# A change to a kernel

A Trainium2 kernel in raw Bass. Each change is traced through the code before it is run; then its result is given, and at the end why.

## The inputs

From the reference program:

~~~python
D_MODEL = 2048
BATCH = 1
SEQ = 256
DEPTH = 1
BRANCH_W = D_MODEL // 2
N_BRANCHES = 3
CONV_A_WIDTH = 31
ATT_PATTERNS = ((128, 1), (512, 4), (2048, 16))
ATT_GROUPS = len(ATT_PATTERNS)
ATT_HEADS = 8
ATT_HEAD_DIM = BRANCH_W // ATT_HEADS
ATT_W = ATT_GROUPS * ATT_HEADS * ATT_HEAD_DIM
ATT_BLOCK = 128
CONV_C_WIDTH = 3
OFF_Q = 2 * BRANCH_W
OFF_K = OFF_Q + ATT_W
OFF_V = OFF_K + ATT_W
OFF_C = OFF_V + ATT_W
OFF_G = OFF_C + 3 * BRANCH_W
N_IN = OFF_G + N_BRANCHES * D_MODEL
MOE_EXPERTS = 64
MOE_TOPK = 8
MOE_GROUPS = 8
MOE_TOPK_GROUPS = 4
MOE_FFN = D_MODEL // 8
MOE_SHARED_FFN = MOE_FFN
MOE_ROUTED_SCALE = 2.5
MOE_BLOCK = 128
LN_EPS = 1e-5
NEG_INF = -1e30
kernel_name = "hybrid_gated_conformer_dilated_shortconv_moe"
_drawn_inputs = setup_inputs
def setup_inputs(seed: int = 0) -> dict:
    key = jax.random.key(seed)
    ks = jax.random.split(key, 21)
    L, D, F = DEPTH, D_MODEL, MOE_FFN
    beta = (8.0 * DEPTH) ** -0.25
    def nrm(k, shape, scale):
        return jax.random.normal(k, shape, jnp.float32) * scale
    return {
        "x": nrm(ks[0], (BATCH, SEQ, D), 1.0),
        "w_in": nrm(ks[1], (L, D, N_IN), D ** -0.5),
        "conv_a_w": nrm(ks[2], (L, CONV_A_WIDTH, BRANCH_W), CONV_A_WIDTH ** -0.5),
        "conv_a_b": nrm(ks[3], (L, BRANCH_W), 0.01),
        "ln_a_g": 1.0 + nrm(ks[4], (L, BRANCH_W), 0.01),
        "ln_a_b": nrm(ks[5], (L, BRANCH_W), 0.01),
        "conv_c_w": nrm(ks[6], (L, CONV_C_WIDTH, BRANCH_W), CONV_C_WIDTH ** -0.5),
        "w_branch": nrm(ks[7], (L, N_BRANCHES, BRANCH_W, D), BRANCH_W ** -0.5),
        "w_out": nrm(ks[8], (L, D, D), D ** -0.5 * beta),
        "ln1_g": 1.0 + nrm(ks[9], (L, D), 0.01),
        "ln1_b": nrm(ks[10], (L, D), 0.01),
        "router_w": nrm(ks[11], (L, D, MOE_EXPERTS), D ** -0.5),
        "router_bias": nrm(ks[12], (L, MOE_EXPERTS), 0.01),
        "w_gate": nrm(ks[13], (L, MOE_EXPERTS, D, F), D ** -0.5),
        "w_up": nrm(ks[14], (L, MOE_EXPERTS, D, F), D ** -0.5),
        "w_down": nrm(ks[15], (L, MOE_EXPERTS, F, D), F ** -0.5 * beta),
        "ws_gate": nrm(ks[16], (L, D, MOE_SHARED_FFN), D ** -0.5),
        "ws_up": nrm(ks[17], (L, D, MOE_SHARED_FFN), D ** -0.5),
        "ws_down": nrm(ks[18], (L, MOE_SHARED_FFN, D), MOE_SHARED_FFN ** -0.5 * beta),
        "ln2_g": 1.0 + nrm(ks[19], (L, D), 0.01),
        "ln2_b": nrm(ks[20], (L, D), 0.01),
    }
def setup_inputs(seed=0):
    import zlib
    import numpy as np
    out = dict(_drawn_inputs(seed))
    spreads = {}
    factors = {'conv_a_b': 3.419, 'ln_a_g': 4.488, 'ln_a_b': 10.77, 'ln2_g': 33.893, 'ln2_b': 33.377}
    for name, (base, spread) in spreads.items():
        noise = np.random.default_rng([zlib.crc32(name.encode()), seed]).standard_normal(out[name].shape)
        drawn = base * np.exp(spread * noise) if base else spread * noise
        out[name] = __import__('jax').numpy.asarray(drawn.astype(out[name].dtype))
    for name, factor in factors.items():
        out[name] = (out[name] * factor).astype(out[name].dtype)
    return out
~~~

## The kernel

This version passes the check below. Parts that the changes do not touch are left out, as marked.

~~~python
from contextlib import ExitStack
import concourse.bass as bass
from concourse import mybir
P = 128
F32 = mybir.dt.float32
F32R = mybir.dt.float32r
I32 = mybir.dt.int32
U32 = mybir.dt.uint32
ACT = mybir.ActivationFunctionType
ALU = mybir.AluOpType
AX_X = mybir.AxisListType.X
KB = 1024
# ... lines 13 to 27 left out
NARROW = 32
RING = 6
class Unit:
    def __init__(self, base, length, i, j, sums_before=0):
        self.n = base + length * i + j
        self.ring = j % 4
        self.bank = j % 2
        self.half = j % 2
        self.more = isinstance(i, int) and 4 <= base + length * i + j < 8
        self.raw = (j // 2) % 2 + (2 if self.more else 0)
        self.raw_count = base // 4 + (length // 4) * i + j // 4
        if isinstance(i, int) and base + length * i + j < 8:
            self.raw_count = 1
        self.bank_count = sums_before // 2 + (length // 2) * i + j // 2
        self.first = isinstance(i, int) and base + length * i + j < 4
        self.first_bank = isinstance(i, int) and base + length * i + j < 2
def build(nc, x, w_in, conv_a_w, conv_a_b, ln_a_g, ln_a_b, conv_c_w, w_branch, w_out, ln1_g, ln1_b,
# ... lines 45 to 47 left out
    TOK = x.shape[1]
    TT = TOK // P
    KT = D // P
    C = conv_a_w.shape[2]
    CT = C // P
    TAPS_A = conv_a_w.shape[1]
    TAPS_C = conv_c_w.shape[1]
    HEADS = CT
    ATT_W = N_GROUPS_ATT * C
    OFF_Q = 2 * C
    OFF_C = OFF_Q + 3 * ATT_W
    OFF_G = OFF_C + 3 * C
# ... lines 60 to 66 stand in the diff
    BLOCKS = TOK // SLOTS
    MAX_JOBS = TOK * TOPK // SLOTS
    N_PAR = TAPS_A + 3 + TAPS_C
    HALF = HEADS // 2
    assert TT == 2 and KT == 16 and CT == 8 and FT == 2
    ctx = ExitStack()
    with ctx:
        base0 = -(-nc.sbuf_base // 32) * 32
        def at(name, shape, dt, kb):
            return nc.alloc_sbuf_tensor_at(name, shape, dt, offset=base0 + int(kb * KB))
# ... lines 77 to 135 left out
        ring = [at(f"ring{r}", [P, 2, 2048], F32, 16 * r) for r in range(RING)]
# ... lines 137 to 168 left out
        extra = at("extra", [P, E], F32, 195.75)
        job_ends = at("job_ends", [P, E], F32, 196)
        over_row = at("over_row", [P, E], F32, 196.25)
# ... lines 172 to 185 left out
        hidden = at("hidden", [P, F], F32, 199.5)
        select = at("select", [P, TT, 4 * SLOTS], F32R, 200.5)
        ht = at("ht", [P, FT, 2 * SLOTS], F32, 202.5)
# ... lines 189 to 192 left out
        before = at("before", [P, P], F32, 205.75)
# ... lines 194 to 250 left out
        s_w = [sem(f"s_w{r}") for r in range(RING)]
        s_jobw = [sem(f"s_jobw{r}") for r in range(RING)]
        s_first_down = [sem(f"s_first_down{j}") for j in range(2)]
        s_first_rows = sem("s_first_rows")
        s_unit, s_select, s_gathered, s_xt, s_wmm, s_slotw, s_sig, s_hidden, s_hturned, s_ht = map(sem, (
            "s_unit", "s_select", "s_gathered", "s_xt", "s_wmm", "s_slotw", "s_sig", "s_hidden", "s_hturned", "s_ht"))
# ... lines 257 to 271 left out
        for name, n, length in (("qk0", 6, 4), ("v0", 3, 4), ("aval", CT // 4, 4), ("agate", CT // 4, 4),
                                ("qk1", 6, 4), ("v1", 3, 4), ("cc", CT // 4, 4), ("ch", CT // 4, 4),
                                ("cb", CT // 4, 4), ("gb", 3, 24), ("out", KT // 4, 4)):
            segs.append(seg(name, n, length, units, sums_units))
# ... lines 276 to 308 left out
        def tiles(ring, u, tok):
            if tok:
                return ring[:, u.ring, :].rearrange("p (t c) -> p t c", c=512)
            return ring[:, u.ring, :].rearrange("p (t c) -> p t c", t=KT)
        def is_first_unit(u):
            return isinstance(u.n, int) and u.n == 0
        def in_first_pair(u):
            return isinstance(u.n, int) and u.n < 2
# ... lines 317 to 322 left out
        def stream(eng, per_unit, evacuate, after, evicts_first=()):
            prev = None
            for s in segs:
                def body(i, s=s, prev=prev):
                    for j in range(s["len"]):
                        u = unit_of(s, i, j)
                        late = isinstance(i, int) and i == 0 and (s["name"], j) in evicts_first
                        if not late:
                            per_unit(s["name"], i, j, u)
                        if j >= 3:
                            evacuate(s["name"], i, j - 3, unit_of(s, i, j - 3))
                        elif not (isinstance(i, int) and i == 0):
                            jj = s["len"] + j - 3
                            evacuate(s["name"], i - 1, jj, unit_of(s, i - 1, jj))
                        elif prev is not None:
                            jj = prev["len"] + j - 3
                            evacuate(prev["name"], prev["n"] - 1, jj, unit_of(prev, prev["n"] - 1, jj))
                        if late:
                            per_unit(s["name"], i, j, u)
                        after(s["name"], i, j)
                for i in range(s["n"] if s["unroll"] else s["peel"]):
                    body(i)
                if not s["unroll"]:
                    with eng.Fori(s["peel"], s["n"]) as i:
                        body(i)
                prev = s
        LAST_OUT = KT // 4 - 1
# ... lines 350 to 362 stand in the diff
            return 32 * (unit_number(p, j) // RING + 1)
# ... lines 364 to 374 stand in the diff
            body(0, 0)
# ... lines 376 to 390 stand in the diff
            return 4 * q if isinstance(q, int) and q < 2 else 4 * q + 4
# ... lines 392 to 398 stand in the diff
            if isinstance(p, int) and p in (4, 5):
                return [(0, 32, 0), (32, 64, 0), (64, WIDE, 0), (WIDE, WIDE + NARROW, 1)]
            return [(0, SLOTS, 0), (SLOTS, 2 * SLOTS, 1)]
        def job_count(eng):
            eng.wait_ge(s_jobs, 1)
            return eng.value_load(jobs[0:1, 0:1], min_val=0, max_val=MAX_JOBS)
        def evacuated(eng, name):
            for r in range(2):
                eng.wait_ge(s_ev[r], at_seg[name]["sums"] // 2)
        def for_more_jobs(eng, n_jobs, job, then=None):
            with eng.If(n_jobs > 0):
                with eng.Fori(0, MAX_JOBS // 2) as i:
                    with eng.If(n_jobs > 2 * i):
# ... lines 412 to 414 left out
        def job_tokens(i):
            return 8 * QUADS + 4 * i
# ... lines 417 to 425 left out
        def _(sp):
            for tt in range(TT):
                sp.dma_start(x_rows[:, tt, :], x2[tt * P:(tt + 1) * P, :]).then_inc(s_x[tt], 16)
            def load_parameters():
                row = 0
                for v, k in ((conv_a_w[0, 0:16], 16), (conv_a_w[0, 16:TAPS_A], TAPS_A - 16), (conv_a_b, 1), (ln_a_g, 1),
                             (ln_a_b, 1), (conv_c_w[0], TAPS_C)):
                    sp.dma_start(par_rows[row:row + k, :], v).then_inc(s_par, 16)
                    row += k
            for s in segs:
                def body(i, s=s):
                    for c in range(s["len"] // 2):
                        u = unit_of(s, i, 2 * c)
                        if is_first_unit(u):
                            whole = raw[u.raw][:, :].rearrange("p (t c) -> p t c", t=KT)
                            for h, landed in enumerate((s_raw_first, s_raw[u.raw])):
                                part = slice(h * (KT // 2), (h + 1) * (KT // 2))
                                sp.dma_start(whole[:, part, :], chunk(s["name"], i, c)[:, part, :]).then_inc(landed, 16)
                            continue
                        if not (u.first or u.more):
                            sp.wait_ge(s_lo, u.n - 2)
                        if by_token(s["name"]):
                            dst = raw[u.raw][:, :].rearrange("p (t c) -> p t c", t=CT)
                        else:
                            dst = raw[u.raw][:, :].rearrange("p (t c) -> p t c", t=KT)
                        sp.dma_start(dst, chunk(s["name"], i, c)).then_inc(s_raw[u.raw], 16)
                for i in range(s["peel"]):
                    body(i)
                if s["name"] == "qk0":
                    load_parameters()
                with sp.Fori(s["peel"], s["n"]) as i:
                    body(i)
            for n, v in enumerate((sh_gate_v, sh_up_v)):
                sp.wait_ge(s_lo, units - 2 + 2 * n)
                for a in range(2):
                    sp.dma_start(ring[n][:, a, :], v[0:1, :, a * 2048:(a + 1) * 2048].rearrange("e p m -> (e p) m")
                                 ).then_inc(s_w[n], 16)
            sp.wait_ge(s_mm, units)
            def pair_source(j, e):
                if j < 4:
                    return (gate_v, up_v)[j // 2][e, :, bass.ds(j % 2 * 2048, 2048)]
                return down_v[e, :, bass.ds(j - 4, 1), :].rearrange("e p t c -> e p (t c)")
            def load_whole(j, e, r, landed):
                sp.dma_start(ring[r][:, :, :].rearrange("p a m -> p (a m)"),
                             (gate_v, up_v, down_rows_v)[j // 2][bass.ds(e, 1), :, :].rearrange("e p m -> (e p) m")
                             ).then_inc(landed, 16)
            def load_light(p, experts):
# ... lines 473 to 479 stand in the diff
            def load_quad(q, extra):
                if is_first(q):
                    experts = [E - KNOWN + m for m in range(4)]
                else:
                    experts = [sp.value_load(expert_at[0:1, bass.ds(first_place(q) + m, 1)], min_val=0, max_val=E - 1)
                               for m in range(8 if is_light(q) else 4)]
                for k in range(2):
                    p = 2 * q + k
                    if is_light(q):
                        load_light(p, experts[4 * k:4 * k + 4])
                        continue
                    pair = (experts[k], experts[2 + k]) if is_mixed(q) else (experts[2 * k], experts[2 * k + 1])
                    for j in range(6):
                        if is_first_pair(p) and j >= 4:
                            continue
                        n = j + 2 if is_first_pair(p) else unit_number(p, j)
# ... lines 496 to 502 stand in the diff
                            sp.dma_start(ring[r][:, a, :], pair_source(j, bass.ds(pair[a], 1)).rearrange("e p m -> (e p) m")
                                         ).then_inc(s_w[r], 16)
                        if isinstance(n, int) and n in (RING - 1, RING + 1):
                            f = n // RING
                            if f == 0:
                                sp.wait_ge(s_shifted[1], 1)
                            else:
                                sp.wait_ge(s_hlo, 2)
                            sp.dma_start(first_downs[f][:, :, :], pair_source(4 + f, bass.ds(E - KNOWN, 2)
                                                                              ).rearrange("e p m -> p e m")
                                         ).then_inc(s_first_down[f], 16)
                if is_first(q):
                    sp.wait_ge(s_perm, 1)
            def load_shared_down():
                sp.wait_ge(s_unit, unit_number(2 * QUAD_SHARED, 0) - RING)
                sp.dma_start(ring[0][:, :, :], sh_down_v[0]).then_inc(s_w[0], 16)
            quads(sp, load_quad, load_shared_down)
            def load_job(i):
# ... lines 521 to 528 stand in the diff
            for tt in range(TT):
                for half in range(2):
                    cols = slice(half * (D // 2), (half + 1) * (D // 2))
                    sp.wait_ge(s_out[tt], half + 1)
                    sp.dma_start(out2[tt * P:(tt + 1) * P, cols], acc[:, tt, cols]).then_inc(s_done, 16)
            sp.wait_ge(s_done, 16 * 4)
        @block.gpsimd
        def _(pool):
            pool.memset(ident[:, :], 0.0).then_inc(s_pool, 1)
            pool.memset(ones[:, :], 1.0).then_inc(s_const, 1)
# ... lines 539 to 596 left out
            pool.wait_ge(s_comb, 8 * QUADS)
# ... lines 598 to 600 left out
        def _(act):
# ... lines 602 to 606 left out
            def split(name, i, j, u):
# ... lines 608 to 618 left out
                if not u.first:
# ... lines 620 to 622 left out
            def evacuate(name, i, j, u):
                main = ps_proj[u.bank][:, 0:TOK]
                if name in ("qk0", "qk1"):
                    both = q_k[:, bass.ds(i, 1), j, :]
                    act.wait_ge(s_mm, u.n + 1)
                    nc.scalar.activation(both.rearrange("p a c -> p (a c)"), main, ACT.Copy).then_inc(s_main, 1)
# ... lines 629 to 635 left out
                elif name == "aval":
                    dst = a_pad[:, bass.ds(4 * i + j, 1), TAPS_A - 1:].rearrange("p a c -> p (a c)")
                    if j == 0 and isinstance(i, int):
# ... lines 639 to 644 left out
                elif name == "cc":
                    if j < 3 and isinstance(i, int) and i == 0:
                        act.wait_ge(s_conv, CT * (TAPS_A - 1) + j + 1)
                    elif j == 3 and isinstance(i, int) and i == 0:
# ... lines 649 to 692 left out
            def after(name, i, j):
                first = isinstance(i, int) and i == 0
                if name in ("aval", "cc"):
                    attend(int(name == "cc"), 4 * i + j)
                if name in ("agate", "ch") and first:
                    attend(int(name == "ch"), 8 + j)
                if not first and j == 0 and name == "ch":
                    act.wait_ge(s_acent, 1)
                    nc.scalar.activation(a_sq[:, :, :], branch[:, 0, :, :], ACT.Square).then_inc(s_asq, 1)
                if not first and j == 0 and name == "cb":
                    act.wait_ge(s_avar, 1)
                    nc.scalar.activation(a_rstd[:, :], a_mean[:, :], ACT.Sqrt).then_inc(s_astd, 1)
                if not first and j >= 2 and name == "cb":
# ... lines 706 to 710 left out
                if name == "gb" and j == 3:
                    if first:
# ... lines 713 to 715 left out
                if name == "out" and first and j == 1:
                    for c in range(3):
                        round_merged(c)
                if name == "out" and first and j == 3:
# ... lines 720 to 744 left out
            turn_rows(1)
            for n in (4, 6):
                take_tokens(n)
            act.wait_ge(s_logit, 1)
            nc.scalar.activation(scores[:, :, :], swing[0][:, 0:TT * E].rearrange("p (a e) -> p a e", a=TT),
                                 ACT.Sigmoid).then_inc(s_score, 1)
            round_rows(1)
            def take_gathered(q, first, banks):
                for t in range(first, first + 4):
# ... lines 754 to 761 stand in the diff
                    act.wait_ge(s_hidden, p)
                nc.scalar.activation(gate_sig[:, :], ps_proj[k][:, 0:F], ACT.Silu).then_inc(s_sig, 1)
            def take_hidden(p):
                act.wait_ge(s_hturned, p + 1)
                nc.scalar.activation(ht[:, :, :], swing[0][:, 0:F].rearrange("p (f c) -> p f c", f=FT),
                                     ACT.Copy).then_inc(s_ht, 1)
            def take_spread(n):
                act.wait_ge(s_spread, n + 1)
                nc.scalar.activation(spread_t[:, :, :], swing[int(is_first(n))].rearrange("p (k c) -> p k c", k=2),
                                     ACT.Copy).then_inc(s_spreadt, 1)
            def take_rows(p, y, extra):
                if is_first_pair(p):
                    act.wait_ge(s_first_rows, 1)
                else:
                    act.wait_ge(s_unit, units_with_rows(p))
                if isinstance(p, int) and p == 1:
# ... lines 778 to 781 left out
            for tt in range(TT):
                act.wait_ge(s_unit if tt else s_shgu, tt + 1)
                nc.scalar.activation(sh_hidden[tt][:, :], ps_proj[tt][:, 0:F], ACT.Silu).then_inc(s_shsig, 1)
            take_gathered(0, 0, first_banks)
            act.wait_ge(s_shturn, 1)
            for f in range(FT):
                nc.scalar.activation(sh_ht[f][:, :], swing[0][:, f * TOK:(f + 1) * TOK], ACT.Copy).then_inc(s_shht, 1)
            take_gathered(0, 4, first_banks)
            for tt in range(TT):
# ... lines 791 to 804 stand in the diff
                take_gathered(q + 1, 0, quad_banks)
                take_hidden(2 * q + 1)
                take_gathered(q + 1, 4, quad_banks)
                take_rows(2 * q + 1, 1, extra)
            quads(act, quad, lambda: None)
            n_jobs = job_count(act)
            def job_spread(i, bank):
                act.wait_ge(s_spread, QUADS + i + 1)
                nc.scalar.activation(spread_t[:, 0, :], bank[:, 0:TOK], ACT.Copy).then_inc(s_spreadt, 1)
            for c in range(4):
                if c < 3:
                    act.wait_ge(s_rowchunk, c + 1)
                else:
                    act.wait_ge(s_unit, units_with_rows(PAIRS - 1))
                nc.scalar.activation(y_hi[0][:, c * 512:(c + 1) * 512], y_bank[c], ACT.Copy).then_inc(s_yhic, 1)
            def one_job(i):
                for t in range(4):
                    act.wait_ge(s_gathered, job_tokens(i) + t + 1)
# ... lines 823 to 831 stand in the diff
            for_more_jobs(act, n_jobs, one_job)
            act.wait_ge(s_eps, 1)
            for tt in range(TT):
                act.wait_ge(s_mean, 1)
                nc.scalar.activation(square[:, :], acc[:, tt, :], ACT.Square, bias=minus_mean[:, tt:tt + 1],
                                     accum_out=squares[:, tt:tt + 1]).then_inc(s_square, 1)
                act.wait_ge(s_square, tt + 1)
                nc.scalar.activation(std[:, tt:tt + 1], squares[:, tt:tt + 1], ACT.Sqrt, scale=1.0 / D,
                                     bias=eps).then_inc(s_root, 1)
        @block.vector
        def _(dve):
# ... lines 843 to 875 left out
            def evacuate(name, i, j, u):
# ... lines 877 to 885 left out
                if name in ("qk0", "qk1"):
                    both = q_k[:, bass.ds(i, 1), j, :].rearrange("p a c -> p (a c)")
                    dve.wait_ge(s_main, mains(name, i, j))
                    nc.vector.tensor_tensor(both, rest, both, ALU.add).then_inc(s_ev[u.bank], 1)
# ... lines 890 to 893 left out
                elif name == "agate":
                    n = 4 * i + j
                    if not (isinstance(n, int) and n < 2):
# ... lines 897 to 904 left out
                elif name == "ch":
                    n = 4 * i + j
                    if j == 0 and isinstance(i, int):
# ... lines 908 to 925 left out
                elif name == "cb":
                    n = 4 * i + j
                    if j == 0 and isinstance(i, int):
                        dve.wait_ge(s_att, 4 * HALF)
                    elif not (isinstance(n, int) and n < 2):
# ... lines 931 to 1003 left out
            def after(name, i, j):
                first = isinstance(i, int) and i == 0
                if name == "qk0" and isinstance(i, int) and i == 1 and j == 3:
# ... lines 1007 to 1013 left out
                if name in ("agate", "ch") and first and j == 0:
                    softmax(int(name == "ch"), HALF - 1)
                if name == "qk1" and (j == 3 or not first):
                    conv_tap(4 * i + j - 3, first)
                if name == "v1" and first and j < 3:
                    conv_tap(21 + j, False)
                if name == "v1" and not first and j < 2:
                    conv_tap(24 + 2 * (i - 1) + j, False)
                if name == "cc" and first and j < 3:
                    conv_tap(28 + j, False)
                if first and j == 3 and name == "cc":
# ... lines 1025 to 1027 left out
                if not first and j == 1 and name == "ch":
# ... lines 1029 to 1031 left out
                if first and j == 3 and name == "ch":
# ... lines 1033 to 1038 left out
                if first and j == 3 and name == "cb":
# ... lines 1040 to 1042 left out
                if not first and j == 0 and name == "cb":
# ... lines 1044 to 1053 left out
                if name == "out" and first and j == 1:
                    for c in range(3):
                        merged_rest(c)
                if name == "out" and first and j == 3:
# ... lines 1058 to 1136 left out
            def places_of_experts():
                dve.wait_ge(s_counted, 1)
                dve.wait_ge(s_table, 8)
                step(nc.vector.scalar_tensor_tensor(out=order_key[:, :], in0=count_of[:, :], scalar=float(E),
# ... lines 1141 to 1149 left out
            def take_tables():
                dve.wait_ge(s_turntab, 1)
                nc.vector.tensor_copy(turned_tables[:, :, :], ps_proj[1][0:E, :].rearrange("p (a c) -> p a c", c=P)
                                      ).then_inc(s_order, 1)
            def place_tables():
                dve.wait_ge(s_placed, 1)
                n = TT * E
                nc.vector.tensor_copy(expert_at[:, :], ps_proj[1][:, 2 * n:2 * n + E]).then_inc(s_perm, 1)
                batch((nc.vector.tensor_copy(slot_of[:, :, :], ps_proj[1][:, 0:n].rearrange("p (a e) -> p a e", a=TT)),
                       nc.vector.tensor_copy(weight[:, :, :], ps_proj[1][:, n:2 * n].rearrange("p (a e) -> p a e", a=TT)),
# ... lines 1160 to 1166 stand in the diff
                dve.wait_ge(s_perm, 2)
                step(nc.vector.tensor_scalar(extra[:, :], count_of[:, :], 0.0, None, ALU.is_gt))
                for b in range(1, BLOCKS):
                    step(nc.vector.tensor_scalar(over_row[:, :], count_of[:, :], float(b * SLOTS), None, ALU.is_gt))
                    step(nc.vector.tensor_tensor(extra[:, :], extra[:, :], over_row[:, :], ALU.add))
                step(nc.vector.tensor_tensor_scan(job_ends[:, :], ones[:, 0:E], extra[:, :], 0.0, ALU.mult, ALU.add))
            def job_tables():
                numbers = iota_slot[:, 0:MAX_JOBS]
                step(nc.vector.tensor_tensor(job_table[:, :, :], job_ends[:, :].unsqueeze(1).to_broadcast([P, MAX_JOBS, E]),
                                             numbers.unsqueeze(2).to_broadcast([P, MAX_JOBS, E]), ALU.is_le))
                step(nc.vector.tensor_reduce(job_n[:, 0, :], job_table[:, :, :], AX_X, ALU.add))
                step(nc.vector.tensor_tensor(job_table[:, :, :], job_table[:, :, :],
                                             extra[:, :].unsqueeze(1).to_broadcast([P, MAX_JOBS, E]), ALU.mult))
                step(nc.vector.tensor_reduce(job_n[:, 1, :], job_table[:, :, :], AX_X, ALU.add))
                step(nc.vector.tensor_scalar(job_expert[:, :], job_n[:, 0, :], float(E - 1), None, ALU.min))
                step(nc.vector.tensor_tensor(job_n[:, 1, :], numbers, job_n[:, 1, :], ALU.subtract))
                step(nc.vector.tensor_scalar(job_n[:, 1, :], job_n[:, 1, :], 2.0, 2.0, ALU.mult, ALU.add))
# ... lines 1184 to 1190 stand in the diff
                step(nc.vector.tensor_scalar(job_n[:, 0, :], job_n[:, 0, :], float(E), float(TOK), ALU.is_ge, ALU.mult))
                step(nc.vector.tensor_tensor(job_first[:, :], job_n[:, 1, :], job_n[:, 0, :], ALU.max))
                nc.vector.tensor_copy(jobs[:, :], job_ends[:, E - 1:E]).then_inc(s_jobs, 1)
            def select_quad(q, turned):
                if turned:
                    dve.wait_ge(s_spread, q)
                n = 8 if is_light(q) else 4
                places = bass.ds(E - KNOWN if is_first(q) else first_place(q), n)
                w = weight[:, :, places]
                nc.vector.tensor_copy(quad_w[:, :, 0, 0:n], w).then_inc(s_select, 1)
                for tt in range(TT):
                    if is_mixed(q):
                        blocks = select[:, tt, :].rearrange("p (k s) -> p k s", k=2)
                        for begin, wide, place in ((0, WIDE, 12), (WIDE, NARROW, 14)):
# ... lines 1205 to 1231 left out
            def product(p, k):
                dve.wait_ge(s_sig, p + 1)
                if not (isinstance(p, int) and p == 0):
                    dve.wait_ge(s_hturned, p)
                nc.vector.scalar_tensor_tensor(out=hidden[:, :], in0=ps_proj[k][:, F:2 * F], scalar=slot_w[:, k:k + 1],
# ... lines 1237 to 1249 left out
            def select_job(i):
                dve.wait_ge(s_spread, QUADS + i)
                for a in range(2):
                    e = dve.value_load(job_expert[0:1, bass.ds(2 * i + a, 1)], min_val=0, max_val=E - 1)
                    first = dve.value_load(job_first[0:1, bass.ds(2 * i + a, 1)], min_val=0, max_val=TOK)
                    for tt in range(TT):
                        nc.vector.tensor_scalar(select[:, tt, a * SLOTS:(a + 1) * SLOTS],
                                                iota_slot[:, bass.ds(first, SLOTS)],
# ... lines 1258 to 1272 left out
            def add_shared():
                dve.wait_ge(s_acc, 8 * (QUAD_SHARED - 1))
                for n in range(8):
                    if n < 7:
                        dve.wait_ge(s_shd, n + 1)
                    else:
                        dve.wait_ge(s_unit, unit_number(2 * QUAD_SHARED, 0))
# ... lines 1280 to 1282 left out
            def quad(q, extra):
                dve.wait_ge(s_slotw, weighted(q))
                product(2 * q, 0)
                if is_first(q):
                    place_tables()
                else:
                    dve.wait_ge(s_scaled, 2)
                    if not (isinstance(q, int) and q == 1):
# ... lines 1291 to 1293 left out
                if not is_last(q):
                    select_quad(q + 1, True)
                if is_first(q):
                    count_jobs()
                take_rows(2 * q, int(is_last(q)))
                if is_first(q):
                    job_tables()
                product(2 * q + 1, 1)
                if is_last(q):
# ... lines 1303 to 1307 left out
            dve.wait_ge(s_acc, 8 * (QUADS - 1))
            for tt in range(TT):
                add_up(8 * (QUADS - 1), tt, quad_banks)
# ... lines 1311 to 1316 left out
            dve.wait_ge(s_acc, 8 * QUADS)
            for tt in range(TT):
                for c in range(4):
                    n = 4 * tt + c
                    cols = acc[:, tt, c * 512:(c + 1) * 512]
                    dve.wait_ge(s_comb, 8 * QUADS + n + 1)
                    nc.vector.tensor_tensor_reduce(cols, last_bank[n % 4], cols, 1.0, 0.0, ALU.add, ALU.add,
                                                   chunk_sum[:, tt, c:c + 1]).then_inc(s_acc, 1)
            def one_job(i):
                select_job(i)
                dve.wait_ge(s_wmm, QUADS + i + 1)
# ... lines 1328 to 1331 left out
                dve.wait_ge(s_slotw, weighted(QUADS - 1) + 2 * i + 2)
                product(PAIRS + i, 0)
                for half in range(2):
                    dve.wait_ge(s_yhi, 2 * (PAIRS + i - 1) + half + 1)
# ... lines 1336 to 1338 left out
                dve.wait_ge(s_acc, 8 * (QUADS + i + 1))
                for tt in range(TT):
                    add_up(8 * (QUADS + i + 1), tt, job_banks)
                dve.wait_ge(s_acc, 8 * (QUADS + i + 2))
# ... lines 1343 to 1348 left out
            dve.wait_ge(s_acc, 8 * (QUADS + 1))
# ... lines 1350 to 1364 left out
        def _(pe):
# ... lines 1366 to 1541 left out
            for s in segs:
# ... lines 1543 to 1555 left out
                if not s["unroll"]:
                    with pe.Fori(s["peel"], s["n"]) as i:
# ... lines 1558 to 1587 left out
            def shared_in(n, tt):
                w = ring[n][:, :, :].rearrange("p a m -> p (a m)")
# ... lines 1590 to 1598 left out
            pe.wait_ge(s_w[0], 32)
# ... lines 1600 to 1603 left out
            shared_in(0, 1).then_inc(s_unit, 1)
# ... lines 1605 to 1612 left out
            pe.wait_ge(s_w[1], 32)
            shared_in(1, 0).then_inc(s_shgu, 1)
            shared_in(1, 1).then_inc(s_unit, 1)
            def gather_part(q, first, n, banks):
                for t in range(first, first + n):
# ... lines 1618 to 1637 left out
            for f in range(FT):
# ... lines 1639 to 1658 left out
            def shared_down():
                pe.wait_ge(s_w[0], 32 * RING + 16)
                pe.wait_ge(s_xt, 8 * (QUAD_SHARED + 1))
                pe.wait_ge(s_hidden, 2 * QUAD_SHARED)
                for n in range(8):
                    tt, cols = n // 4, slice(n % 4 * 512, (n % 4 + 1) * 512)
                    if n == 3:
                        pe.wait_ge(s_slotw, weighted(QUAD_SHARED))
                    elif n == 4:
                        pe.wait_ge(s_yhi, 4 * QUAD_SHARED)
                        pe.wait_ge(s_ylo, 4 * QUAD_SHARED)
                    for f in range(FT):
                        ins = pe.matmul(shared_bank[n], sh_ht[f][:, tt * P:(tt + 1) * P], ring[0][:, f, cols],
                                        start=(f == 0), stop=(f == FT - 1))
                    ins.then_inc(s_shd if n < 7 else s_unit, 1)
# ... lines 1674 to 1690 stand in the diff
                for j in (2 * m, 2 * m + 1):
                    pe.wait_ge(s_w[unit_slot(p, j)], whole_loads(p, j))
                    both.append(ring[unit_slot(p, j)][:, :, :].rearrange("p a m -> p (a m)"))
                return both
# ... lines 1695 to 1702 stand in the diff
                    for begin, end, a in parts_of(p):
                        ins = pe.matmul(ps_proj[k][begin:end, m * F:(m + 1) * F],
                                        xt[:, t, 2 * k * SLOTS + begin:2 * k * SLOTS + end],
                                        w[a][:, t * F:(t + 1) * F], start=(t == 0), stop=(t == KT - 1))
                ins.then_inc(s_unit, 2)
            def gate_and_up(p, k):
                if in_halves(p):
                    for j in range(4):
                        gate_up(p, j, k, wait_for_halves(p, j))
                else:
                    for m in range(2):
                        gate_up_whole(p, m, k, wait_for_whole(p, m))
            def gate_up(p, j, k, w):
                for t in range(KT // 2):
                    for begin, end, a in parts_of(p):
                        ins = pe.matmul(ps_proj[k][begin:end, j // 2 * F:(j // 2 + 1) * F],
                                        xt[:, j % 2 * (KT // 2) + t, 2 * k * SLOTS + begin:2 * k * SLOTS + end],
                                        w[a][:, t * F:(t + 1) * F], start=(j % 2 == 0 and t == 0),
                                        stop=(j % 2 == 1 and t == KT // 2 - 1))
# ... lines 1722 to 1729 stand in the diff
            def turn_select(k, tt, bank):
                return pe.transpose(bank[:, k * TOK + tt * P:k * TOK + (tt + 1) * P],
                                    select[:, tt, k * P:(k + 1) * P].bitcast(F32), ident[:, :])
            def turn_selects(bank):
                for k in range(2):
                    for tt in range(TT):
                        ins = turn_select(k, tt, bank)
                ins.then_inc(s_spread, 1)
            def rows_free(p, more=False):
                pe.wait_ge(s_ht, p + 1)
                if not is_first_pair(p):
                    pe.wait_ge(s_yhi, 2 * (p - more))
                    pe.wait_ge(s_ylo, 2 * (p - more))
            def down_whole(p, w):
                for c in range(4):
                    for f in range(FT):
                        for begin, end, a in parts_of(p):
                            ins = pe.matmul(y_bank[c][begin:end, :], ht[:, f, begin:end],
                                            w[a][:, f * D + c * 512:f * D + (c + 1) * 512], start=(f == 0), stop=(f == FT - 1))
                ins.then_inc(s_unit, 2)
            def down(p):
                rows_free(p)
                if in_halves(p):
                    for j in (4, 5):
                        down_half(p, j, wait_for_halves(p, j))
                else:
                    down_whole(p, wait_for_whole(p, 2))
            def down_half(p, j, w, by_chunk=False):
                f = j - 4
                for c in range(4):
                    for begin, end, a in parts_of(p):
                        ins = pe.matmul(y_bank[c][begin:end, :], ht[:, f, begin:end],
                                        w[a][:, c * 512:(c + 1) * 512], start=(f == 0), stop=(f == FT - 1))
                    if by_chunk and j == 5 and c < 3:
                        ins.then_inc(s_rowchunk, 1)
                if not is_first_pair(p):
                    ins.then_inc(s_unit, 2 if is_light_pair(p) else 1)
                elif j == 5:
                    ins.then_inc(s_first_rows, 1)
# ... lines 1769 to 1781 left out
            def quad(q, extra):
                p = 2 * q
                pe.wait_ge(s_xt, 8 * (q + 1))
                if extra:
                    pe.wait_ge(s_shacc, 8)
                if not is_first(q):
                    pe.wait_ge(s_hidden, p - 1)
                gate_and_up(p, 0)
                if not is_first(q):
# ... lines 1791 to 1794 left out
                if is_first(q):
# ... lines 1796 to 1799 left out
                if not is_first(q):
# ... lines 1801 to 1805 left out
                if is_first(q):
# ... lines 1807 to 1809 left out
                    pe.wait_ge(s_acc, 8 * q)
                gate_and_up(p, 1)
                if is_last(q):
                    pe.wait_ge(s_spreadt, q + 1)
                    pe.wait_ge(s_yhi, 2 * p)
                    pe.wait_ge(s_ylo, 2 * p)
                    pe.wait_ge(s_hidden, p)
                    combine(8 * q, 0, [(0, 1)], quad_banks)
                    turn_hidden(p)
# ... lines 1819 to 1825 stand in the diff
                    pe.wait_ge(s_spreadt, 1)
                gather_part(q + 1, 0, 4, quad_banks)
                pe.wait_ge(s_spreadt, q + 1)
                turn_hidden(p)
                gather_part(q + 1, 4, 4, quad_banks)
                pe.wait_ge(s_ht, p + 1)
                slot_weights(q + 1, swing[0])
                down(p)
            quads(pe, quad, shared_down)
            n_jobs = job_count(pe)
            pe.wait_ge(s_acc, 8 * QUADS)
            for tt in range(TT):
                for c in range(4):
                    n = 4 * tt + c
                    pe.wait_ge(s_yloc, c + 1)
                    if n >= 4:
                        pe.wait_ge(s_acc, 8 * QUADS + n - 3)
# ... lines 1843 to 1846 left out
            def one_job(i):
                p = PAIRS + i
                pe.wait_ge(s_acc, 8 * (QUADS + i + 1))
# ... lines 1850 to 1870 left out
                pe.wait_ge(s_slotw, weighted(QUADS - 1) + 2 * i + 2)
# ... lines 1872 to 1876 left out
                pe.wait_ge(s_spreadt, QUADS + i + 1)
                for tt in range(TT):
                    combine(8 * (QUADS + i + 1), tt, [(0, 0)], job_banks)
# ... lines 1880 to 1883 left out
def kernel(**inputs):
# ... lines 1885 to 1890 left out
    for name in _INS:
        a = _np.ascontiguousarray(inputs[name])
        arrays[f"in_{name}_dram"] = a
        args.append(nc.dram_tensor(f"in_{name}_dram", a.shape, _mybir.dt.from_np(a.dtype), kind="ExternalInput").ap())
    for i, (shape, dtype) in enumerate(_OUTS):
        dt = _mybir.dt.from_np(_np.dtype(dtype))
        args.append(nc.dram_tensor(f"out_{i}_dram", shape, dt, kind="ExternalOutput").ap())
# ... lines 1898 to 1901 left out
~~~

## The check

Each version is built for the chip and then run in the instruction-level simulator with its race detector on. The run must end, and the outputs must be finite and agree with the reference within bounds. A version can fail by a data race, a semaphore race, a deadlock, NaN or inf, wrong values, a read of memory that it has not written, or a refusal by the build. The simulator fills memory that was never written with NaN and refuses most reads of bytes that still belong to an earlier tile. The race detector takes semaphore waits and drains, with what follows from them, as order. Queue order serves between TensorE's matmuls and transposes, except in the row-tile case below; on another engine it does not order a compute instruction's write after an earlier compute instruction's read, whatever the distance. It also counts as data races, when nothing orders them, two engines on one PSUM bank and 32-partition quadrant, reads included; two matmuls from different row tiles of one tiling mode into one bank and quadrant; and two Pool instructions in which different Q7 cores both read or both write the same 16 partitions, the cores being counted from each operand's start partition. A wait on an engine's compute instruction covers its earlier compute instructions. Most reads of SBUF or PSUM bytes last written under another tensor's name are refused, padding included.

## Change 1, to the kernel above

~~~diff
--- before.py
+++ after.py
@@ -60,7 +60,7 @@
     E = w_gate.shape[1]
     F = w_gate.shape[3]
     FT = F // P
-    QUADS = E // 4 - 1
+    QUADS = E // 4 - 2
     ALPHA = float((2.0 * DEPTH) ** 0.25)
     SCALE = float(P) ** -0.5
     MASKED = NEG / SCALE
@@ -350,13 +350,15 @@
         PAIRS = 2 * QUADS
         QUAD_SHARED = 2
         def is_light_pair(p):
-            return isinstance(p, int) and p in (2, 3)
+            return isinstance(p, int) and p in (2, 3, PAIRS - 2, PAIRS - 1)
         def in_halves(p):
-            return isinstance(p, int) and p < 4
+            return isinstance(p, int) and (p < 4 or PAIRS - 2 <= p < PAIRS)
         def unit_number(p, j):
             if is_light_pair(p):
-                return 12 * (p - 1) + 2 * j
+                return 12 * (p - 1) + 2 * j if p < 4 else 6 * (PAIRS - 2) + 13 + 12 * (p - PAIRS + 2) + 2 * j
             return 6 * p + j + (0 if in_halves(p) else 13)
+        def job_unit(i, j):
+            return 6 * (PAIRS + 2 + i) + 13 + j
         def unit_slot(p, j):
             return (j if in_halves(p) else j + 1) % RING
         def half_loads(p, j):
@@ -364,11 +366,15 @@
         def whole_loads(p, j):
             return 112 + 16 * (p + 2 + (j + 1) // RING)
         def units_with_rows(p):
-            return 12 * p if is_light_pair(p) else unit_number(p, 5) + 1
-        def light_slot(j, g):
-            return (2 * j + g) % RING
+            return unit_number(p, 6) if is_light_pair(p) else unit_number(p, 5) + 1
+        def light_slot(p, j, g):
+            return (unit_number(p, j) + g) % RING
         def light_loads(p, j, g):
-            return 2 * (p - 1) + (2 * j + g) // RING + 1
+            n = unit_number(p, j) + g
+            if p < 4:
+                return 32 * (n // RING + 1)
+            first = unit_number(PAIRS - 2, 0)
+            return whole_loads(PAIRS - 3, (n % RING - 1) % RING) + 32 * ((n - first) // RING + 1)
         def is_first_pair(p):
             return isinstance(p, int) and p == 0
         def quads(eng, body, shared_down):
@@ -376,15 +382,16 @@
             body(1, 0)
             shared_down()
             body(2, 1)
-            with eng.Fori(3, QUADS - 1) as q:
+            with eng.Fori(3, QUADS - 2) as q:
                 body(q, 1)
+            body(QUADS - 2, 1)
             body(QUADS - 1, 1)
         def is_first(q):
             return isinstance(q, int) and q == 0
         def is_last(q):
             return isinstance(q, int) and q == QUADS - 1
         def is_light(q):
-            return isinstance(q, int) and q == 1
+            return isinstance(q, int) and q in (1, QUADS - 1)
         def is_mixed(q):
             return isinstance(q, int) and q == 2
         def first_place(q):
@@ -392,7 +399,7 @@
         def selected(q):
             return 4 * q if isinstance(q, int) and q < 3 else 4 * q + 2
         def weighted(q):
-            return 4 * (q + 1) if is_first(q) else 4 * q + 8
+            return 4 * (q + 1) if is_first(q) else 4 * q + (12 if is_last(q) else 8)
         def parts_of(p):
             if is_light_pair(p):
                 return [(NARROW * a, NARROW * (a + 1), a) for a in range(4)]
@@ -473,7 +480,7 @@
                 for j in range(6):
                     for g in range(2):
                         sp.wait_ge(s_unit, unit_number(p, j) + g - RING + 1)
-                        r = light_slot(j, g)
+                        r = light_slot(p, j, g)
                         for a in range(2):
                             sp.dma_start(ring[r][:, a, :], pair_source(j, bass.ds(experts[2 * g + a], 1)
                                                                        ).rearrange("e p m -> (e p) m")).then_inc(s_w[r], 16)
@@ -496,7 +503,7 @@
                         if not (isinstance(n, int) and n < RING):
                             sp.wait_ge(s_unit, n - RING + 1)
                         r = j + 2 if is_first_pair(p) else unit_slot(p, j)
-                        if not (in_halves(p) or isinstance(p, int) and p == PAIRS - 1 and j >= 4):
+                        if not in_halves(p):
                             load_whole(j, pair[j % 2], r, s_w[r])
                             continue
                         for a in range(2):
@@ -521,8 +528,8 @@
                 at_place = [sp.value_load(job_expert[0:1, bass.ds(2 * i + a, 1)], min_val=0, max_val=E - 1) for a in range(2)]
                 e = [sp.value_load(expert_at[0:1, bass.ds(at_place[a], 1)], min_val=0, max_val=E - 1) for a in range(2)]
                 for j in range(6):
-                    sp.wait_ge(s_unit, unit_number(PAIRS + i, j) - RING + 1)
-                    r = unit_slot(PAIRS + i, j)
+                    sp.wait_ge(s_unit, job_unit(i, j) - RING + 1)
+                    r = (j + 1) % RING
                     load_whole(j, e[j % 2], r, s_jobw[r])
             n_jobs = job_count(sp)
             for_more_jobs(sp, n_jobs, load_job)
@@ -754,8 +761,8 @@
                     act.wait_ge(s_gathered, 8 * q + t + 1)
                     nc.scalar.activation(xt[:, 2 * t:2 * t + 2, :].rearrange("p a c -> p (a c)"), banks[t],
                                          ACT.Copy).then_inc(s_xt, 1)
-            def silu(p, k, extra):
-                act.wait_ge(s_unit, RING if is_first_pair(p) else unit_number(p, 4))
+            def silu(p, k, silu_units):
+                act.wait_ge(s_unit, RING if is_first_pair(p) else silu_units)
                 if is_first_pair(p):
                     act.wait_ge(s_order, 2)
                 else:
@@ -791,14 +798,14 @@
                 act.wait_ge(s_tokturn, 4 * (tt + 1))
                 nc.scalar.activation(acc[:, tt, :], acc[:, tt, :], ACT.Copy, scale=ALPHA).then_inc(s_scaled, 1)
             def quad(q, extra):
-                silu(2 * q, 0, extra)
+                silu(2 * q, 0, unit_number(2 * q, 4))
                 if is_first(q):
                     take_spread(q)
                 take_hidden(2 * q)
                 if not is_first(q):
                     take_spread(q)
                 take_rows(2 * q, int(is_last(q)), extra)
-                silu(2 * q + 1, 1, extra)
+                silu(2 * q + 1, 1, unit_number(2 * q + 1, 4))
                 if is_last(q):
                     take_hidden(2 * q + 1)
                     return
@@ -823,9 +830,9 @@
                     nc.scalar.activation(xt[:, 4 * t:4 * t + 4, 0:2 * SLOTS], swing[t % 2].rearrange("p (a c) -> p a c", a=4),
                                          ACT.Copy).then_inc(s_xt, 1)
                 job_spread(i, swing[1])
-                silu(PAIRS + i, 0, 1)
+                silu(PAIRS + i, 0, job_unit(i, 4))
                 take_hidden(PAIRS + i)
-                act.wait_ge(s_unit, units_with_rows(PAIRS + i))
+                act.wait_ge(s_unit, job_unit(i, 6))
                 for half in range(2):
                     nc.scalar.activation(y_hi[0][:, half * 1024:(half + 1) * 1024], y_half[half][:, :],
                                          ACT.Copy).then_inc(s_yhi, 1)
@@ -1160,7 +1167,8 @@
                        nc.vector.memset(over_row[:, :], float(SLOTS))))
                 batch((nc.vector.memset(over_row[:, 4:12], float(NARROW)),
                        nc.vector.memset(over_row[:, 12:14], float(WIDE)),
-                       nc.vector.memset(over_row[:, 14:16], float(NARROW))))
+                       nc.vector.memset(over_row[:, 14:16], float(NARROW)),
+                       nc.vector.memset(over_row[:, E - 8:E], float(NARROW))))
                 nc.vector.tensor_tensor(count_of[:, :], ps_proj[1][:, 2 * n + E:2 * n + 2 * E], over_row[:, :],
                                         ALU.subtract).then_inc(s_perm, 1)
             def count_jobs():
@@ -1184,7 +1192,7 @@
                 at_place, room = job_n[:, 0, :], job_n[:, 1, :]
                 step(nc.vector.scalar_tensor_tensor(out=room, in0=at_place, scalar=16.0, in1=room,
                                                     op0=ALU.is_ge, op1=ALU.add))
-                for first, more in ((4, 1.0), (12, -2.0), (14, 2.0)):
+                for first, more in ((4, 1.0), (12, -2.0), (14, 2.0), (E - 8, 1.0)):
                     step(nc.vector.tensor_scalar(over_row[:, 0:MAX_JOBS], at_place, float(first), more, ALU.is_ge, ALU.mult))
                     step(nc.vector.tensor_tensor(room, room, over_row[:, 0:MAX_JOBS], ALU.subtract))
                 step(nc.vector.tensor_scalar(room, room, float(NARROW), float(TOK - NARROW), ALU.mult, ALU.min))
@@ -1674,17 +1682,13 @@
             def wait_for_halves(p, j):
                 if is_light_pair(p):
                     for g in range(2):
-                        pe.wait_ge(s_w[light_slot(j, g)], 32 * light_loads(p, j, g))
-                    return [ring[light_slot(j, a // 2)][:, a % 2, :] for a in range(4)]
+                        pe.wait_ge(s_w[light_slot(p, j, g)], light_loads(p, j, g))
+                    return [ring[light_slot(p, j, a // 2)][:, a % 2, :] for a in range(4)]
                 if is_first_pair(p) and j >= 4:
                     pe.wait_ge(s_first_down[j - 4], 16)
                     return [first_downs[j - 4][:, a, :] for a in range(2)]
                 slot = j + 2 if is_first_pair(p) else unit_slot(p, j)
                 pe.wait_ge(s_w[slot], 32 if is_first_pair(p) else half_loads(p, j))
-                return [ring[slot][:, a, :] for a in range(2)]
-            def wait_for_last(j):
-                slot = unit_slot(PAIRS - 1, j)
-                pe.wait_ge(s_w[slot], whole_loads(PAIRS - 1, j) + 16)
                 return [ring[slot][:, a, :] for a in range(2)]
             def wait_for_whole(p, m):
                 both = []
@@ -1695,8 +1699,8 @@
             def wait_for_job(i, m):
                 both = []
                 for j in (2 * m, 2 * m + 1):
-                    pe.wait_ge(s_jobw[unit_slot(PAIRS + i, j)], 16 * (i + 1))
-                    both.append(ring[unit_slot(PAIRS + i, j)][:, :, :].rearrange("p a m -> p (a m)"))
+                    pe.wait_ge(s_jobw[(j + 1) % RING], 16 * (i + 1))
+                    both.append(ring[(j + 1) % RING][:, :, :].rearrange("p a m -> p (a m)"))
                 return both
             def gate_up_whole(p, m, k, w):
                 for t in range(KT):
@@ -1722,8 +1726,7 @@
                 ins.then_inc(s_unit, 2 if is_light_pair(p) else 1)
             def turn_hidden(p):
                 pe.wait_ge(s_hidden, p + 1)
-                contiguous = in_halves(p) or isinstance(p, int) and p == PAIRS - 1
-                by_feature = hidden[:, :].rearrange("p (f c) -> p f c" if contiguous else "p (c f) -> p f c", f=FT)
+                by_feature = hidden[:, :].rearrange("p (f c) -> p f c" if in_halves(p) else "p (c f) -> p f c", f=FT)
                 for f in range(FT):
                     ins = pe.transpose(swing[0][:, f * P:(f + 1) * P], by_feature[:, f, :], ident[:, :])
                 ins.then_inc(s_hturned, 1)
@@ -1819,7 +1822,7 @@
                     combine(8 * q, 1, [(0, 1)], quad_banks)
                     rows_free(p)
                     for j in (4, 5):
-                        down_half(p, j, wait_for_last(j), True)
+                        down_half(p, j, wait_for_halves(p, j), True)
                     return
                 pe.wait_ge(s_select, selected(q + 2))
                 if is_first(q):
~~~

### Trace

1. The diff, in order.
 - QUADS goes from E//4-1 to E//4-2 (15 to 14), so PAIRS goes from 30 to 28.
 - `is_light_pair`, `in_halves` and `unit_number` gain the last two pairs; `job_unit` is new.
 - `units_with_rows`, `light_slot` and `light_loads` are rewritten (ring slots, s_w, s_unit).
 - `quads` peels QUADS-2; `is_light` and `weighted` gain the last quad.
 - SP: light loads use the new slot, the special load of the last pair's downs goes, and job loads use `job_unit` and `(j + 1) % RING`.
 - ACT: `silu` takes its s_unit count as an argument; the job's waits use `job_unit`.
 - DVE: `over_row` gains a memset of E-8:E, and the room table gains (E - 8, 1.0).
 - PE: `wait_for_halves` uses the new helpers, `wait_for_last` goes, `wait_for_job` and `turn_hidden` are simplified, and the last downs use `wait_for_halves`.

2. Expert coverage. Quad 0 takes 4 and quad 1 takes 8 from `first_place` 4. Quad 2 takes 4 from 12. Quads 3..12 take 4 each from 16 up to 52..55. Quad 13 starts at 4*13+4 = 56 and takes 8, ending at 63. All 64 places occur once, and E-8 = 56 agrees with the tables.

3. Peeling. The bodies are 0, 1, shared, 2, Fori 3..11, 12, 13. Does a symbolic q ever have to prepare the light quad? `select_quad(q + 1, True)` for 13 runs in body(12), where q+1 is an int, so `is_light` holds. The loop's last trip, 11, prepares quad 12, an ordinary quad. Pairs 24 and 25 are ints outside (26, 27), so they stay whole. That closes.

4. Unit numbering. Light pairs 2 and 3 give 12..35; shared down makes 36; pair 4 starts at 6*4+13 = 37. Pair 25 covers 163..168. Pair 26: 6*26+13 = 169; pair 27: 181, ending at 193. `job_unit(0, 0)` = 6*30+13 = 193. PE adds 2 after each of four `gate_up` calls and after both `down_half` calls, since `ins.then_inc(s_unit, 2 if is_light_pair(p) else 1)`: 12 per pair. The numbers join without a gap.

5. Ring slots. 169 % 6 = 1, which continues pair 25 (slot (j+1)%6 for unit 163+j). 193 % 6 = 1, so jobs use (j+1)%6. Loads of 169 wait for s_unit >= 164; s_unit steps from 163 to 165 when pair 25's gate matmuls end, after which slot 1 is free. Unit 174 (slot 0) waits for 169, where pair 25's down matmuls end. Unit 175 waits for 170, met at 171 after units 169 and 170 were read. Job unit 193 waits for 188, met at 189 after slot 1's unit 187 was read. No overwrite before the read.

6. `light_loads`. For p < 4, 32*(n//6+1) with n = 12(p-1)+2j+g equals the old 32*(2(p-1)+(2j+g)//6+1). For the last pairs, is the base right for slot 0? Units 0..35 put 192 on every slot; slot 0 gains 16 from shared down. Whole loads by pairs 4..25 add 22*16 = 352: 544 on slots 1..5 and 560 on slot 0. `whole_loads(25, j)` is 112+16*27 = 544 for j 0..4 and 560 for j = 5. The index (n%6-1)%6 sends slot 0 to 5 and slot 1 to 0. Unit 169 then waits for 576, unit 174 for 592, unit 175 for 608. Two DMAs of 16 per unit give exactly those totals, and the slot's next DMAs are held back by s_unit until PE has used it. So full counts, which the Trainium skill's DMA page requires before data may be taken as landed, are what each wait demands.

7. Could SP and PE wait on each other? A light pair needs 24 unit loads over two pairs, each waiting only for units five or more back; PE takes them two at a time in order. A pair of loads n, n+1 needs s_unit up to n-4, which is already complete when PE needs them. No cycle. Job loads come later in SP's order and need 188 at first.

8. ACT. `silu(26)` waits for unit_number(26,4) = 177, four double units after 169. `silu(27)` waits for 189. `take_rows(26)` uses `units_with_rows` = 181; the last chunk waits for 193, reached by the last j = 5 matmul; chunks 0..2 follow s_rowchunk, still incremented by `by_chunk`. For p = 2 and 3 the new value is 24 and 36, as 12p was. Job: silu waits for 197, rows for 199, matching whole increments of 2. All close.

9. Selection and weight counts. `selected(14)` = 58: two quads of 4, the mixed one of 6, eleven of 4, with the light one at 4 as `selected(2)` = 8 shows. `weighted(12)` = 56 and `weighted(13)` = 64, a light step of 8 as from 4 to 12 at quad 1; jobs go on from 64. The bodies in the omitted 1205 to 1231 and the slot weights code are not visible; the visible `select_quad` keys on `is_light(q)`.

10. Layout. Light downs come from `down_v`, one f per load, so `hidden` must be turned contiguously; `in_halves` is true for 26 and 27. Gate halves use t 0..7 and 8..15 with `xt[:, j % 2 * (KT // 2) + t, ...]`. Four column parts of 32 fill partitions 0..127 of each bank. Gate finishes j = 0, 1 before up starts, so, by the skill's PSUM rule on clearing bits, no open group in the bank is cleared.

11. Capacities. `over_row` is 64, then 32 at 4..11, 96 at 12..13, 32 at 14..15 and 32 at 56..63; the new memset is disjoint from the others in its batch and follows the whole-row memset of the batch before. Room in units of 32 at k = 0: places 4..11 give 2-1 = 1; 12..13 give 3; 14..15 give 1; 16..55 give 3-1 = 2; 56..63 give 1. These equal the capacities. An expert with 256 tokens at place 60 leaves 224, four jobs at 32, 96, 160 and 224, inside the clamp TOK-NARROW = 224.

12. Last quad on PE. `rows_free(p)` still precedes the downs, and `wait_for_halves(p, j)` has a light branch that returns four views for a = 0..3. `wait_for_last` is called nowhere in the printed code. SP reads eight values for a light quad, as at quad 1.

13. Weighing. The riskiest new access is PE reading ring slots in pairs 26 and 27; `light_loads` with base 544 or 560 closes it. The remaining doubt is left-out code that might name quad 1 or the old last pair directly, and the peeled body's registers on SP. Nothing printed leads to a failure, so the forecast is a pass.

Verdict before the run: it passes the check (chance of passing: 82 in 100).

### Result

The version passed the check. It also gave the right result on a Trainium2 chip.

## Why change 1 passed

A near version deadlocked:

~~~text
DeadlockException: Deadlock detected!
simulate(): machine quiescent with 9 timeline(s) still parked — deadlock:
  Core 0: DVE waits for an instruction of its own.
  The program has branches, so an instruction said to be still to come may never run.
  Core 0: DVE is stuck at I-4776 (EventSemaphore, just before kernel.py:1243): s_slotw (Sem201) is 60 and must be >= 64. DVE I-4971 (TensorReduce, kernel.py:1338) would add 1, but comes 88 instructions after this wait, on the same engine; 1 more instruction would add to it.
[cut]
~~~

From that version to this one:

~~~diff
--- before.py
+++ after.py
@@ -383,6 +383,7 @@
             shared_down()
             body(2, 1)
-            with eng.Fori(3, QUADS - 1) as q:
+            with eng.Fori(3, QUADS - 2) as q:
                 body(q, 1)
+            body(QUADS - 2, 1)
             body(QUADS - 1, 1)
         def is_first(q):
~~~

The easiest place to break is the quad before the new light quad, because each quad prepares its successor. `select_quad(q + 1, True)` on DVE, like `slot_weights(q + 1, swing[0])` on PE, must already treat quad 13 as light. `is_light(q)` answers true only for an `int`, so the decision is made while the program is emitted. The line that keeps it right is `body(QUADS - 2, 1)`: quad 12 is peeled, q+1 is the integer 13, and eight places are prepared. `eng.Fori(3, QUADS - 2)` then ends at quad 11, which prepares the ordinary quad 12.

The near version ran quad 12 inside `Fori(3, QUADS - 1)`. There q+1 is symbolic, so quad 13 was prepared as an ordinary quad. The counts fit: `weighted(12)` is 56; an ordinary step of 4 gives 60, while `weighted(13)`, reached with an integer, is 64. The message says s_slotw "is 60 and must be >= 64", with DVE waiting for its own later instruction. The stuck wait is `dve.wait_ge(s_slotw, weighted(q))` in body(13): the line that the message names is the instruction of `product`, which follows it, and the job's own wait asks for at least 66. The lines that increment s_slotw are left out, but the step of 4 follows from `weighted` and the message. The deciding rule comes from the code.

The trace in hindsight. Step 3 decided it: it asked whether a symbolic q ever prepares the light quad and closed this with body(12). Step 9 supplies the matching counts, 56 and 64, and left open the omitted selection and weight code; the pass settles that code for this input. There is a slip in step 7: it is the light quad that needs 24 unit loads over two pairs, and each light pair needs 12, as step 4 counts; the argument there is not affected. Recounting confirms 169 to 193 for the last two pairs' units, loads of 576, 592 and 608, and `selected(14)` = 58. Step 13's doubt about left-out code that might name quad 1 or the old last pair is settled by the run and by the right result on the chip.

To carry over. When a special case decided by an integer test moves to a new loop index, check that the iteration before it is also emitted with an integer index if that iteration prepares the next one. Compare the semaphore total that it leaves with the one the special case waits for.
